# A change to a kernel

A Trainium2 kernel in raw Bass. Each change is traced through the code before it is run; then its result is given, and at the end why.

## The inputs

From the reference program:

~~~python
D_MODEL = 1024
BATCH = 1
SEQ = 256
DEPTH = 1
DEC_BATCH = 8
DEC_SEQ = 1
PAST_LEN = 2048
PAGE_SIZE = 128
HEAD_DIM = 64
D_RWKV = D_MODEL
N_HEADS = D_RWKV // HEAD_DIM
D_DECAY_LORA = 64
D_AAA_LORA = 64
D_GATE_LORA = 128
GN_EPS = 64e-5
D_CONV = D_MODEL
CONV_WIDTH = 31
LN_EPS = 1e-5
N_EXPERTS = 64
N_GROUPS = 8
TOPK_GROUPS = 4
TOP_K = 8
D_EXPERT = 256
D_SHARED = 256
ROUTED_SCALE = 2.5
MOE_BLOCK = 256
RMS_EPS = 1e-6
O_R = 0
O_K = O_R + D_RWKV
O_V = O_K + D_RWKV
O_W = O_V + D_RWKV
O_A = O_W + D_DECAY_LORA
O_G = O_A + D_AAA_LORA
C_RWKV = O_G + D_GATE_LORA
O_GLU = C_RWKV
O_MIX = O_GLU + 2 * D_CONV
C_IN = O_MIX + 2 * D_MODEL
kernel_name = 'rwkv7_conformer_conv_moe_hybrid_step'
~~~

The reference program's inputs, by name, type and shape:

~~~text
x_prompt: float32 [1, 256, 1024]
x_sample: float32 [8, 1, 1024]
state_wkv: float32 [1, 8, 16, 64, 64]
state_shift: float32 [1, 8, 1024]
state_conv: float32 [1, 8, 30, 1024]
norm1_g: float32 [1, 1024]
w_in: float32 [1, 1024, 7424]
mu_shift: float32 [1, 3328]
w0: float32 [1, 1024]
w_decay_up: float32 [1, 64, 1024]
a0: float32 [1, 1024]
a_up: float32 [1, 64, 1024]
g_up: float32 [1, 128, 1024]
k_k: float32 [1, 1024]
k_a: float32 [1, 1024]
r_k: float32 [1, 16, 64]
gn_g: float32 [1, 1024]
gn_b: float32 [1, 1024]
conv_w: float32 [1, 31, 1024]
conv_b: float32 [1, 1024]
cln_g: float32 [1, 1024]
cln_b: float32 [1, 1024]
w_out: float32 [1, 1024, 1024]
norm2_g: float32 [1, 1024]
w_router: float32 [1, 1024, 64]
e_bias: float32 [1, 64]
w_gate: float32 [1, 64, 1024, 256]
w_up: float32 [1, 64, 1024, 256]
w_down: float32 [1, 64, 256, 1024]
ws_gate: float32 [1, 1024, 256]
ws_up: float32 [1, 1024, 256]
ws_down: float32 [1, 256, 1024]
normf_g: float32 [1024]
~~~

## The kernel

This version passes the check below. Parts that the changes do not touch are left out, as marked.

~~~python
import numpy as np
from contextlib import ExitStack
import concourse.bass as bass
from concourse import mybir
F32 = mybir.dt.float32
U32 = mybir.dt.uint32
I32 = mybir.dt.int32
ALU = mybir.AluOpType
ACT = mybir.ActivationFunctionType
AX = mybir.AxisListType
D = 1024
NP = 256
NS = 8
NT = NP + NS
NCOL = NP + 2 * NS
KT = D // 128
NG = 4
CH = 64
NCH = NP // CH
NU = 2 * NCH
CW = 31
NE, FE = 64, 256
SLOTS = 64
MAXPASS = (NT + SLOTS - 1) // SLOTS
GN_EPS, LN_EPS, RMS_EPS = 64e-5, 1e-5, 1e-6
EXP_M05 = float(np.exp(-0.5))
LEVELS = (2, 4, 8, 16, 32)
C_R, C_K, C_V, C_LORA = 0, D, 2 * D, 3 * D
C_GLU_A = 3 * D + 256
C_GLU_B = C_GLU_A + D
C_MIX_A = C_GLU_A + 2 * D
C_MIX_B = C_MIX_A + D
GROUP_SECTIONS = (C_R, C_K, C_V, C_GLU_B, C_GLU_A, C_MIX_A, C_MIX_B)
NSEC = len(GROUP_SECTIONS)
NZ = 2 * NSEC
VECS = ('mu_shift', 'w0', 'a0', 'k_k', 'k_a', 'r_k', 'gn_g', 'gn_b', 'conv_b', 'cln_g', 'cln_b')
VROWS = {'mu_shift': 26}
# ... lines 38 to 41 left out
NVEC = _n
def constants():
# ... lines 44 to 60 left out
    parts['lower_group'] = np.tile((g[None, :] < g[:, None]).reshape(1, 64), (128, 1))
    parts['slot'] = np.tile(np.arange(SLOTS * MAXPASS)[None, :], (128, 1))
# ... lines 63 to 75 left out
CONST_ARRAY, CONST_OFF = constants()
NCONST = CONST_ARRAY.shape[1]
def layer_step(nc, A, out, stop=9):
    ctx = ExitStack()
    with ctx:
        def sb(name, shape, dt=F32):
            return ctx.enter_context(nc.sbuf_tensor(name, shape, dt))
        def sem(name):
            return ctx.enter_context(nc.semaphore(name))
        class Arena:
            def __init__(self, base, start, end):
                self.base, self.at, self.end = base, start, end
            def take(self, *dims):
                n = int(np.prod(dims))
                ap = self.base[:, self.at:self.at + n]
                self.at += n
                assert self.at <= self.end, (self.at, self.end)
                names = 'abcd'[:len(dims)]
                if len(dims) > 1:
                    ap = ap.rearrange(f"p ({' '.join(names)}) -> p {' '.join(names)}",
                                      **{names[i]: dims[i] for i in range(len(dims))})
                return ap
        TOTAL = 53200
# ... lines 99 to 101 left out
        K = {k: const[:, a:b] for k, (a, b) in CONST_OFF.items()}
        ident = K['ident']
        xrow = keep.take(3, D)
        grow = keep.take(D)
        VC = keep.take(NVEC)
        omu = keep.take(26)
        oka = keep.take(KT)
        CWT = keep.take(KT, CW)
        stat = keep.take(16)
        front0 = keep.at
        F = Arena(big, front0, TOTAL)
        C = F.take(KT, NCOL)
        GB = F.take(KT, NCOL)
        MA = F.take(KT, NCOL)
        after_groups0 = F.at
        xT = F.take(KT, NCOL)
        NW = 2
# ... lines 119 to 121 left out
        TW = F.take(NCOL)
        SG = F.take(NCOL)
        zs = F.take(2, NCOL + 1)
        LZ = F.take(3, 2, NCOL)
        DC = F.take(2, NCOL)
        AA = F.take(2, NCOL)
        G = F.take(2, NCOL)
        SB = F.take(2, NCOL)
        GA = F.take(2, NCOL)
        KK = F.take(2, NCOL)
        SQ = F.take(2, NCOL)
        INV = F.take(2, NCOL)
        O = F.take(2, NCOL)
        PP = F.take(2, NCH, CH + 1)
        IP = F.take(2, NCH, CH)
        UU = F.take(2, CW - 1 + NCOL)
        AR = F.take(NU, 2, CH)
        BP = F.take(NU, CH)
        KP = F.take(NU, CH)
# ... lines 141 to 150 left out
        QS = F.take(2, 6, NS)
        QR = F.take(256)
        QV = F.take(6, CH)
        SM = F.take(16, CH)
        SMT = F.take(16, CH)
        SA = F.take(16)
        OS = F.take(16)
        OR = F.take(256)
        SCR = F.take(2, 256)
        SCB = F.take(2, NS, CW)
        SCT = F.take(NS, CW)
        UR = F.take(256)
        QVV = F.take(16)
        SCR8 = F.take(NS)
        zero1 = F.take(1)
        VD = SMT.rearrange("p a b -> p (a b)").rearrange("p (u r n) -> p u r n", u=NU, r=2)
# ... lines 167 to 172 left out
        CD = P2.take(KT, NCOL)
        CS = P2.take(KT, NCOL)
        lnr = P2.take(NCOL)
        hrow_x = P2.take(3, D)
        qd = [nc.dram_tensor(f"qd{g}", (48, 256), F32).ap() for g in range(NG)]
        od = [nc.dram_tensor(f"od{g}", (128, 16), F32).ap() for g in range(NG)]
        ps = [ctx.enter_context(nc.psum_tensor(f"bank{i}", [128, 512], F32)) for i in range(8)]
        ZP, B = ps[0:2], ps[2:8]
# ... lines 181 to 190 left out
        S = {n: sem(n) for n in names}
# ... lines 192 to 195 left out
        def counted(eng):
            cnt = {}
            def note(ins, name):
                cnt[name] = cnt.get(name, 0) + 1
                ins.then_inc(S[name], 1)
            def link(ins, name):
                note(ins, name)
                eng.wait_ge(S[name], cnt[name])
            return note, link
        def wait(eng, name, k):
            if k > 0:
                eng.wait_ge(S[name], k)
        def z_kind(n):
            if n == 0:
                return 'dve'
            if n == 1:
                return 'dve'
            i = (n - 2) % NZ
            return 'act' if i in (6, 7) or i >= 10 else 'dve'
        def z_wait_free(eng, n):
            if n >= 2:
                kind = z_kind(n - 2)
                eng.wait_ge(S[f'z_free_{kind}'], sum(z_kind(m) == kind for m in range(n - 1)))
        vcol = lambda name, j: VC[:, VOFF[name] + j:VOFF[name] + j + 1]
        mucol = lambda i: VC[:, VOFF['mu_shift'] + i:VOFF['mu_shift'] + i + 1]
        w_in = A['w_in'][0].rearrange("(k p) c -> p k c", p=128)
        halves = ((0, 64), (64, 128))
        PASS = NE * SLOTS
        yrows = nc.dram_tensor("yrows", (MAXPASS * PASS, D), F32).ap()
        NSLOT = 4
        ring0 = TOTAL - NSLOT * 3 * 2048
        assert P2.at <= ring0, (P2.at, ring0)
        E = Arena(big, front0, ring0)
        x2p = E.take(3, D)
# ... lines 230 to 240 left out
        NEP = NE + 4
# ... lines 242 to 244 left out
        OH = [E.take(3, SLOTS) for _ in range(2)]
        code, code8, gate8 = E.take(3, NE), E.take(3, 8), E.take(3, 8)
        rowf, rowu = E.take(3, 8), E.take(3, 8).bitcast(U32)
        E8 = E.take(8, NE)
        xeT = [E.take(KT, SLOTS) for _ in range(2)]
        hsg = E.take(2 * SLOTS)
        hT = [E.take(2, SLOTS) for _ in range(2)]
        ye = [E.take(D) for _ in range(4)]
        slot_w = []
        for i in range(NSLOT):
            W_ = Arena(big, ring0 + i * 6144, ring0 + (i + 1) * 6144)
            slot_w.append((W_.take(KT, FE), W_.take(KT, FE), W_.take(2, D)))
        back = big[:, ring0:ring0 + 24 * D].rearrange("p (t j d) -> p t j d", t=3, j=8)
        ps_x, ps_h, ps_y = (ps[0], ps[1]), (ps[2], ps[3]), ((ps[4], ps[5]), (ps[6], ps[7]))
        for n in """wg_in wu_in wd_in""".split():
            for i in range(NSLOT):
                S[f'{n}{i}'] = sem(f'{n}{i}')
        for i in range(4):
            S[f'y_out{i}'] = sem(f'y_out{i}')
        for i in range(5):
            S[f'back_in{i}'] = sem(f'back_in{i}')
        for n in """
          gx_mm ov_out code_ready sum_ready ov_pe ov_act ov_dve sc_ready2 hsg_ready grow_in wr_in h2_ready
          h2std_ready x2_ready x2t_mm x2t_ready rt_mm sc_ready mk_ready pos_mm cnt_ready shg_mm shs_ready
          shh_ready shd_mm shy_ready oh_ready xet_ready h_mm sig_ready ht_ready yx_mm ye_act ye_dve ov_w
          fin_std fin_ready fin_out sp_own rout_ready
        """.split():
            S[n] = sem(n)
        def load_item(sp, part, slot, src):
            dst = slot_w[slot][part]
            if part < 2:
                ap = src.rearrange("(p k) f -> p k f", k=KT)
            else:
                ap = src.rearrange("(j p) d -> p j d", p=128)
            sp.dma_start(dst, ap).then_inc(S[('wg_in', 'wu_in', 'wd_in')[part] + str(slot)], 16)
        def expert_w(part, e):
            name = ('w_gate', 'w_up', 'w_down')[part]
            if isinstance(e, int):
                return A[name][0, e]
            return A[name][0, bass.ds(e, 1)].rearrange("a r c -> (a r) c")
        def moe_sp(sp):
# ... lines 286 to 292 left out
            for e in range(3):
                for part in range(3):
                    load_item(sp, part, e + 1, expert_w(part, e))
            sp.wait_ge(S['x2_ready'], 3)
            sp.dma_start(grow, A['normf_g'].rearrange("(a d) -> a d", a=1).partition_broadcast(128)) \
              .then_inc(S['grow_in'], 16)
            sp.wait_ge(S['shg_mm'], 4)
            load_item(sp, 0, 0, expert_w(0, 3))
            load_item(sp, 1, 0, expert_w(1, 3))
            sp.wait_ge(S['shy_ready'], 6)
            load_item(sp, 2, 0, expert_w(2, 3))
            with sp.Fori(1, NE // 4) as i:
# ... lines 305 to 313 left out
            for c in range(1, MAXPASS):
                with sp.If(count > SLOTS * c):
                    if c == 1:
                        sp.wait_ge(S['yx_mm'], NE)
                    with sp.Fori(0, NE) as e:
                        n = (c - 1) * NE + e
                        if c == 1:
                            with sp.If(e > 0):
                                sp.wait_ge(S['ov_pe'], 3 * n)
                                sp.sem_inc(S['sp_own'], 1)
                        else:
                            sp.wait_ge(S['ov_pe'], 3 * n)
                        for part, name in enumerate(('w_gate', 'w_up', 'w_down')):
                            ap = expert_w(part, e)
                            ap = (ap.rearrange("(p k) f -> p k f", k=KT) if part < 2
                                  else ap.rearrange("(j p) d -> p j d", p=128))
                            sp.dma_start(slot_w[0][part], ap).then_inc(S['ov_w'], 16)
            sp.wait_ge(S['fin_ready'], 3)
            sp.dma_start(out['y_p'][0].rearrange("(t p) d -> p t d", p=128), xrow[:, 0:2, :]).then_inc(S['fin_out'], 16)
            sp.dma_start(out['y_s'][:, 0, :], xrow[0:NS, 2, :]).then_inc(S['fin_out'], 16)
            sp.wait_ge(S['fin_out'], 32)
        TAIL = (0, 2, 1)
        def tile_rows(t):
            return 128 if t < 2 else NS
        def moe_pe(pe, note, mm):
# ... lines 339 to 354 left out
            sw = slot_w[0]
            for j in range(2):
                for part in range(2):
                    if j == 0:
                        pe.wait_ge(S[('wg_in0', 'wu_in0')[part]], 16)
                    for k in range(KT):
                        ins = mm(ps[2 * part + j][:, 0:NT], sw[part][:, k, 128 * j:128 * j + 128], x2T[:, k, :],
                                 k == 0, k == KT - 1)
                    note(ins, 'shg_mm')
            pe.wait_ge(S['mk_ready'], 1)
            for t in range(3):
                for s in range(t + 1):
# ... lines 367 to 373 left out
            for n, (t, h) in enumerate((t, h) for t in range(3) for h in range(2)):
# ... lines 375 to 379 left out
                note(ins, 'shd_mm')
            pe.wait_ge(S['rout_ready'], 1)
            pe.wait_ge(S['shy_ready'], 6)
            def gather_rows(bank, oh):
                for k in range(KT):
                    for t in range(3):
                        r = tile_rows(t)
                        ins = mm(bank[:, SLOTS * k:SLOTS * k + SLOTS], x2p[0:r, t, 128 * k:128 * k + 128],
                                 oh[0:r, t, :], t == 0, t == 2)
                return ins
            def collect(e, b):
                pe.wait_ge(S['oh_ready'], e + 1)
                if not (isinstance(e, int) and e < 2):
                    pe.wait_ge(S['xet_ready'], e - 1)
                note(gather_rows(ps_x[b % 2], OH[b % 2]), 'gx_mm')
            def gate_up(e, i, b):
                s = (b + 1) % 4
                turns = i + (2 if b == 3 else 1)
                pe.wait_ge(S['xet_ready'], e + 1)
                if not (isinstance(e, int) and e < 2):
                    pe.wait_ge(S['ht_ready'], e - 1)
                for part in range(2):
                    pe.wait_ge(S[('wg_in', 'wu_in')[part] + str(s)], 16 * turns)
                    for j in range(2):
                        c = SLOTS * (2 * part + j)
                        for k in range(KT):
                            ins = mm(ps_h[b % 2][:, c:c + SLOTS], slot_w[s][part][:, k, 128 * j:128 * j + 128],
                                     xeT[b % 2][:, k, :], k == 0, k == KT - 1)
                note(ins, 'h_mm')
            def down(e, i, b):
                s = (b + 1) % 4
                turns = i + (2 if b == 3 else 1)
                pe.wait_ge(S['ht_ready'], e + 1)
                pe.wait_ge(S[f'wd_in{s}'], 16 * turns)
                if not (isinstance(e, int) and e < 2):
                    pe.wait_ge(S['ye_act'], e - 1)
                    pe.wait_ge(S['ye_dve'], e - 1)
                for h in range(2):
                    for j in range(2):
                        ins = mm(ps_y[b % 2][h][0:SLOTS, :], hT[b % 2][:, j, :], slot_w[s][2][:, j, 512 * h:512 * h + 512],
                                 j == 0, j == 1)
                note(ins, 'yx_mm')
            def four(i):
                for b in range(4):
                    e = 4 * i + b
                    collect(e + 1, b + 1)
                    gate_up(e, i, b)
                    if b:
                        down(e - 1, i, b - 1)
                    elif not isinstance(i, int):
                        down(e - 1, i - 1, 3)
            collect(0, 0)
            four(0)
            with pe.Fori(1, NE // 4) as i:
                four(i)
            down(NE - 1, NE // 4 - 1, 3)
            pe.wait_ge(S['cnt_ready'], 1)
            count = pe.value_load(cnti[0:1, 0:1])
            for c in range(1, MAXPASS):
                with pe.If(count > SLOTS * c):
                    if c == 1:
                        pe.wait_ge(S['ye_act'], NE)
                        pe.wait_ge(S['ye_dve'], NE)
                    with pe.Fori(0, NE) as e:
                        n = (c - 1) * NE + e + 1
                        pe.wait_ge(S['ov_dve'], 4 * n - 3)
                        gather_rows(ps_x[0], OH[0]).then_inc(S['ov_pe'], 1)
                        pe.wait_ge(S['ov_act'], 3 * n - 2)
                        pe.wait_ge(S['ov_w'], 48 * n)
                        for part in range(2):
                            for j in range(2):
                                cc = SLOTS * (2 * part + j)
                                for k in range(KT):
                                    ins = mm(ps_h[0][:, cc:cc + SLOTS], slot_w[0][part][:, k, 128 * j:128 * j + 128],
                                             xeT[0][:, k, :], k == 0, k == KT - 1)
                        ins.then_inc(S['ov_pe'], 1)
                        pe.wait_ge(S['ov_dve'], 4 * n - 1)
                        for h in range(2):
                            for j in range(2):
                                ins = mm(ps_y[0][h][0:SLOTS, :], hT[0][:, j, :],
                                         slot_w[0][2][:, j, 512 * h:512 * h + 512], j == 0, j == 1)
                        ins.then_inc(S['ov_pe'], 1)
        def moe_act(act, note, link, fn):
            for t in range(3):
# ... lines 464 to 479 left out
            for j in range(2):
                act.wait_ge(S['shg_mm'], 2 * j + 1)
                note(fn(sgs[:, j, :], ps[j][:, 0:NT], ACT.Sigmoid), 'shs_ready')
            def turned(e, b):
                act.wait_ge(S['gx_mm'], e + 1)
                if not (isinstance(e, int) and e < 2):
                    act.wait_ge(S['h_mm'], e - 1)
                note(fn(xeT[b % 2].rearrange("p k n -> p (k n)"), ps_x[b % 2][:, 0:KT * SLOTS], ACT.Copy), 'xet_ready')
            def sigma(e, b):
                act.wait_ge(S['h_mm'], e + 1)
                if not (isinstance(e, int) and e < 1):
                    act.wait_ge(S['ht_ready'], e)
                note(fn(hsg, ps_h[b % 2][:, 0:2 * SLOTS], ACT.Sigmoid), 'sig_ready')
            def store(e, b, turns):
                act.wait_ge(S['yx_mm'], e + 1)
                if not (isinstance(turns, int) and turns < 1):
                    act.wait_ge(S[f'y_out{b % 4}'], 16 * turns)
                note(fn(ye[b % 4][0:SLOTS, 0:512], ps_y[b % 2][0][0:SLOTS, :], ACT.Copy), 'ye_act')
                act.wait_ge(S['ye_act'], e + 1)
                act.wait_ge(S['ye_dve'], e + 1)
                act.dma_start(yrows[bass.ds(e * SLOTS, SLOTS), :], ye[b % 4][0:SLOTS, :]) \
                    .then_inc(S[f'y_out{b % 4}'], 16)
            def four(i):
                for b in range(4):
                    e = 4 * i + b
                    turned(e + 1, b + 1)
                    sigma(e, b)
                    if b:
                        store(e - 1, b - 1, i)
                    elif not isinstance(i, int):
                        store(e - 1, 3, i - 1)
            turned(0, 0)
            four(0)
            with act.Fori(1, NE // 4) as i:
                four(i)
            store(NE - 1, 3, NE // 4 - 1)
            act.wait_ge(S['cnt_ready'], 1)
            count = act.value_load(cnti[0:1, 0:1])
            for c in range(1, MAXPASS):
                with act.If(count > SLOTS * c):
                    if c == 1:
                        act.wait_ge(S['y_out0'], 16 * (NE // 4))
                    with act.Fori(0, NE) as e:
                        n = (c - 1) * NE + e + 1
                        act.wait_ge(S['ov_pe'], 3 * n - 2)
                        fn(xeT[0].rearrange("p k n -> p (k n)"), ps_x[0][:, 0:KT * SLOTS], ACT.Copy) \
                            .then_inc(S['ov_act'], 1)
                        act.wait_ge(S['ov_pe'], 3 * n - 1)
                        fn(hsg, ps_h[0][:, 0:2 * SLOTS], ACT.Sigmoid).then_inc(S['ov_act'], 1)
                        act.wait_ge(S['ov_pe'], 3 * n)
                        fn(ye[0][0:SLOTS, 0:512], ps_y[0][0][0:SLOTS, :], ACT.Copy).then_inc(S['ov_act'], 1)
                        act.wait_ge(S['ov_act'], 3 * n)
                        act.wait_ge(S['ov_dve'], 4 * n)
                        act.dma_start(yrows[bass.ds(e * SLOTS + PASS * c, SLOTS), :], ye[0][0:SLOTS, :]) \
                            .then_inc(S['ov_out'], 16)
                        act.wait_ge(S['ov_out'], 16 * n)
            for n, t in enumerate(TAIL):
                r = tile_rows(t)
# ... lines 538 to 541 left out
        def moe_dve(dve, note, link, v):
            M, AD = ALU.mult, ALU.add
# ... lines 544 to 603 left out
            link(v.tensor_copy(cnti, cntf), 'cnt_ready')
            def onehot(e, b):
                if not (isinstance(e, int) and e < 2):
                    dve.wait_ge(S['gx_mm'], e - 1)
                col = posm[:, :, e:e + 1] if isinstance(e, int) else posm[:, :, bass.ds(e, 1)]
                note(v.tensor_tensor(OH[b % 2], K['slot'][:, 0:SLOTS].unsqueeze(1).broadcast_to([128, 3, SLOTS]),
                                     col.broadcast_to([128, 3, SLOTS]), ALU.is_equal), 'oh_ready')
            onehot(0, 0)
            onehot(1, 1)
            for j in range(2):
                dve.wait_ge(S['shs_ready'], j + 1)
                link(v.tensor_tensor(sgs[:, j, :], sgs[:, j, :], ps[j][:, 0:NT], M), chain)
                dve.wait_ge(S['shg_mm'], 2 * j + 2)
                note(v.tensor_tensor(hsh[:, j, :], sgs[:, j, :], ps[2 + j][:, 0:NT], M), 'shh_ready')
            for n, (t, h) in enumerate((t, h) for t in range(3) for h in range(2)):
# ... lines 619 to 621 left out
                note(v.tensor_tensor(x, x, ps[(4, 5, 6, 1, 2, 3)[n]][0:r, :], AD), 'shy_ready')
            def hidden(e, b):
                dve.wait_ge(S['sig_ready'], e + 1)
                if not (isinstance(e, int) and e < 2):
                    dve.wait_ge(S['yx_mm'], e - 1)
                note(v.tensor_tensor(hsg, hsg, ps_h[b % 2][:, 0:2 * SLOTS], M), 'hsg_ready')
                dve.wait_ge(S['hsg_ready'], e + 1)
                note(v.tensor_tensor(hT[b % 2].rearrange("p j n -> p (j n)"), hsg,
                                     ps_h[b % 2][:, 2 * SLOTS:4 * SLOTS], M), 'ht_ready')
            def take(e, b, turns):
                dve.wait_ge(S['yx_mm'], e + 1)
                if not (isinstance(turns, int) and turns < 1):
                    dve.wait_ge(S[f'y_out{b % 4}'], 16 * turns)
                note(v.tensor_copy(ye[b % 4][0:SLOTS, 512:1024], ps_y[b % 2][1][0:SLOTS, :]), 'ye_dve')
            def four(i):
                for b in range(4):
                    e = 4 * i + b
                    onehot(e + 2, b + 2)
                    hidden(e, b)
                    if b:
                        take(e - 1, b - 1, i)
                    elif not isinstance(i, int):
                        take(e - 1, 3, i - 1)
            four(0)
            for t in range(3):
                link(v.tensor_scalar(code[:, t, :], K['slot'][:, 0:NE], float(SLOTS), 1.0, M, AD), chain)
            link(v.tensor_tensor(code, code, posm[:, :, 0:NE], AD), chain)
# ... lines 649 to 657 left out
                link(v.tensor_reduce(gate8[:, t, :], E8, AX.X, AD), chain)
            link(v.tensor_scalar(rowf, code8, -1.0, None, AD), chain)
            link(v.tensor_copy(rowu, rowf), 'code_ready')
            with dve.Fori(1, NE // 4) as i:
                four(i)
            take(NE - 1, 3, NE // 4 - 1)
            count = dve.value_load(cnti[0:1, 0:1])
            for c in range(1, MAXPASS):
                with dve.If(count > SLOTS * c):
                    if c == 1:
                        dve.wait_ge(S['gx_mm'], NE + 1)
                        dve.wait_ge(S['y_out0'], 16 * (NE // 4))
                    with dve.Fori(0, NE) as e:
                        n = (c - 1) * NE + e + 1
                        v.tensor_tensor(OH[0], K['slot'][:, SLOTS * c:SLOTS * c + SLOTS].unsqueeze(1)
                                        .broadcast_to([128, 3, SLOTS]),
                                        posm[:, :, bass.ds(e, 1)].broadcast_to([128, 3, SLOTS]),
                                        ALU.is_equal).then_inc(S['ov_dve'], 1)
                        dve.wait_ge(S['ov_act'], 3 * n - 1)
                        v.tensor_tensor(hsg, hsg, ps_h[0][:, 0:2 * SLOTS], M).then_inc(S['ov_dve'], 1)
                        dve.wait_ge(S['ov_dve'], 4 * n - 2)
                        v.tensor_tensor(hT[0].rearrange("p j n -> p (j n)"), hsg, ps_h[0][:, 2 * SLOTS:4 * SLOTS], M) \
                            .then_inc(S['ov_dve'], 1)
                        dve.wait_ge(S['ov_pe'], 3 * n)
                        v.tensor_copy(ye[0][0:SLOTS, 512:1024], ps_y[0][1][0:SLOTS, :]).then_inc(S['ov_dve'], 1)
                        dve.wait_ge(S['ov_out'], 16 * n)
            dve.wait_ge(S['grow_in'], 32)
            q = 0
            def finish(n, t):
                r = tile_rows(t)
                dve.wait_ge(S['fin_std'], n + 1)
                link(v.reciprocal(stat[0:r, 6 + t:7 + t], stat[0:r, 3 + t:4 + t]), chain)
                note(v.scalar_tensor_tensor(out=xrow[0:r, t, :], in0=xrow[0:r, t, :], scalar=stat[0:r, 6 + t:7 + t],
                                            in1=grow[0:r, :], op0=M, op1=M), 'fin_ready')
# ... lines 692 to 700 left out
                    finish(n - 1, TAIL[n - 1])
            finish(2, TAIL[2])
        def moe_pool(pool):
            pool.wait_ge(S['code_ready'], 1)
            for b in range(4):
                pool.wait_ge(S[f'y_out{b}'], 16 * (NE // 4))
            pool.wait_ge(S['cnt_ready'], 1)
            count = pool.value_load(cnti[0:1, 0:1])
            for c in range(MAXPASS):
                with pool.If(count > SLOTS * c):
                    with pool.If(count < SLOTS * (c + 1) + 1):
                        if c:
                            pool.wait_ge(S['ov_out'], 16 * NE * c)
                        q = -1
                        for t in TAIL:
                            r = tile_rows(t)
                            for j in range(8):
                                if j == 0 or (j == 4 and t < 2):
                                    q += 1
                                pool.indirect_dma_start(
                                    out=back[0:r, t, j, :], out_offset=None, in_=yrows[0:PASS * (c + 1), :],
                                    in_offset=bass.IndirectOffsetOnAxis(ap=rowu[0:r, t, j:j + 1], axis=0)) \
                                    .then_inc(S[f'back_in{q}'], 16)
# ... lines 724 to 764 left out
            def mm(out_, lhsT, rhs, start=True, stop=True):
                return nc.tensor.matmul(out_, lhsT=lhsT, rhs=rhs, start=start, stop=stop)
# ... lines 767 to 788 left out
            def z_tile(n):
                q = n // 2
                if n % 2 == 0:
                    pe.wait_ge(win_in[q % NW], 16 * (q // NW + 1))
                z_wait_free(pe, n)
                for k in range(KT):
                    ins = mm(ZP[n % 2][:, 0:NCOL], wring[q % NW][:, k, 128 * (n % 2):128 * (n % 2) + 128],
                             xT[:, k, :], k == 0, k == KT - 1)
                note(ins, 'zt_mm')
# ... lines 798 to 805 left out
                def ring_bank():
                    i = ring[0]
                    ring[0] += 1
                    wait(pe, 'tr_free', i - 2)
                    return B[(1, 4, 5)[i % 3]]
# ... lines 811 to 847 left out
                def tr_units(src, h):
                    bank = ring_bank()
                    for u in range(4 * h, 4 * h + 4):
                        ins = nc.tensor.transpose(bank[:, 128 * (u % 4):128 * (u % 4) + 128], src[:, u, :], ident)
                    note(ins, 'tr_mm')
                def tr_v(p):
                    bank = ring_bank()
                    for c in range(NCH):
                        ins = nc.tensor.transpose(
                            bank[:, 128 * c:128 * c + 128],
                            VD[:, NCH * p + c, :, :].rearrange("p r n -> p (r n)"), ident)
                    note(ins, 'tr_mm')
                def tr_samples():
                    bank = ring_bank()
                    for p in range(2):
                        ins = nc.tensor.transpose(bank[0:48, 128 * p:128 * p + 128],
                                                  QS[:, p, :, :].rearrange("p q s -> p (q s)"), ident)
                    note(ins, 'tr_mm')
                def tr_conv_state():
                    pe.wait_ge(scr_in, 16 * (g + 1))
                    bank = ring_bank()
                    for p in range(2):
                        for h in range(2):
                            ins = nc.tensor.transpose(bank[:, 240 * p + 120 * h:240 * p + 120 * h + 120],
                                                      SCR[0:120, h, 128 * p:128 * p + 128], ident[0:120, 0:120])
                    note(ins, 'tr_mm')
                def tr_new_conv():
                    bank = ring_bank()
                    for p in range(2):
                        ins = nc.tensor.transpose(bank[0:46, 128 * p:128 * p + 128], UU[:, p, 256:302], ident)
                    note(ins, 'tr_mm')
# ... lines 879 to 986 left out
            def fn(out_, in_, f, **kw):
                return nc.scalar.activation(out_, in_, f, **kw)
# ... lines 989 to 1012 left out
            def shift_part(n, i):
                act.wait_ge(S['zt_mm'], n + 1)
                note(fn(zs[:, n % 2, 1:NCOL + 1], ZP[n % 2][:, 0:NCOL], ACT.Copy, scale=mucol(i)), 'zs_ready')
# ... lines 1016 to 1025 left out
                def from_ring():
                    i = ring[0]
                    ring[0] += 1
                    act.wait_ge(S['tr_mm'], i + 1)
                    return B[(1, 4, 5)[i % 3]]
# ... lines 1031 to 1050 left out
                def gate_tile(i):
                    act.wait_ge(S['zt_mm'], z0 + i + 1)
                    dst = GA[:, i - 10, :] if i < 12 else GB[:, 2 * g + i - 12, :]
                    note(fn(dst, ZP[(z0 + i) % 2][:, 0:NCOL], ACT.Sigmoid), 'z_free_act')
                def copy_units(dst, h):
                    b = from_ring()
                    note(fn(dst[:, 4 * h:4 * h + 4, :].rearrange("p u n -> p (u n)"), b[:, :], ACT.Copy), 'tr_free')
                def copy_v(p):
                    b = from_ring()
                    bu = b[:, :].rearrange("p (u n) -> p u n", u=NCH)
                    for lo, hi in halves:
                        nc.scalar.activation(V_bd[lo:hi, NCH * p:NCH * p + NCH, lo:hi], bu[lo:hi, :, lo:hi], ACT.Copy)
                    fn(V_st[0:64, NCH * p:NCH * p + NCH, :], bu[0:64, :, 0:64], ACT.Copy)
                    note(fn(V_st[64:128, NCH * p:NCH * p + NCH, :], bu[64:128, :, 64:128], ACT.Copy), 'tr_free')
                def copy_samples():
                    b = from_ring()
                    wait(act, 'qv_sent', 16 * g)
                    note(fn(QR[0:48, :], b[0:48, 0:256], ACT.Copy), 'tr_free')
                def copy_conv_state():
                    b = from_ring()
                    for p in range(2):
                        ins = fn(SCB[:, p, :, 0:CW - 1],
                                 b[:, 240 * p:240 * p + 240].rearrange("p (s w) -> p s w", s=NS), ACT.Copy)
                    note(ins, 'tr_free')
                def copy_new_conv():
                    b = from_ring()
                    wait(act, 'conv_out', 32 * g)
                    note(fn(UR[0:46, :], b[0:46, 0:256], ACT.Copy), 'tr_free')
# ... lines 1079 to 1122 left out
        def _(dve):
            note, link = counted(dve)
            v = nc.vector
            M, AD, SU = ALU.mult, ALU.add, ALU.subtract
# ... lines 1127 to 1143 left out
            def shifted(n, i, dst):
                dve.wait_ge(S['zs_ready'], (n if n < 2 else 2 + 6 * ((n - 2) // NZ) + (n - 2) % NZ) + 1)
                note(v.scalar_tensor_tensor(out=dst, in0=ZP[n % 2][:, 0:NCOL], scalar=omu[:, i:i + 1],
                                            in1=zs[:, n % 2, 0:NCOL], op0=M, op1=AD), 'z_free_dve')
# ... lines 1148 to 1150 left out
            for g in range(NG):
# ... lines 1152 to 1159 left out
                R_, K_, V_ = LZ[:, 0], LZ[:, 1], LZ[:, 2]
# ... lines 1161 to 1223 left out
                def taps():
                    for w in range(CW):
                        for p in range(2):
                            acc, u = C[:, 2 * g + p, 0:NP], UU[:, p, w:w + NP]
                            cw = CWT[:, 2 * g + p, w:w + 1]
                            if w:
                                dve.wait_ge(S['tap'], 62 * g + 2 * w + p - 1)
                            if w == 0:
                                note(v.tensor_scalar(acc, u, cw, col('conv_b', p), M, AD), 'tap')
                            else:
                                note(v.scalar_tensor_tensor(out=acc, in0=u, scalar=cw, in1=acc, op0=M, op1=AD), 'tap')
                            yield
                tap = taps()
                def some_taps(n):
                    for _ in range(n):
                        next(tap, None)
# ... lines 1240 to 1424 left out
_INS = ['x_prompt', 'x_sample', 'state_wkv', 'state_shift', 'state_conv', 'norm1_g', 'w_in', 'mu_shift', 'w0',
# ... lines 1426 to 1428 left out
_OUTS = [('y_p', (1, NP, D)), ('y_s', (NS, 1, D)), ('wkv_p', (1, 1, 16, CH, CH)), ('shift_p', (1, 1, D)),
         ('conv_p', (1, 1, CW - 1, D)), ('wkv_s', (1, NS, 16, CH, CH)), ('shift_s', (1, NS, D)),
         ('conv_s', (1, NS, CW - 1, D))]
def kernel(**inputs):
    import concourse.bacc as _bacc
    from concourse.bass_utils import run_bass_kernel_spmd as _run
    nc = _bacc.Bacc("TRN2", target_bir_lowering=False, num_devices=1)
    arrays = {f"in_{n}": np.ascontiguousarray(inputs[n]) for n in _INS}
    arrays["in_const"] = CONST_ARRAY
    A = {n[3:]: nc.dram_tensor(n, a.shape, F32, kind="ExternalInput").ap() for n, a in arrays.items()}
    out = {n: nc.dram_tensor(f"out_{n}", shape, F32, kind="ExternalOutput").ap() for n, shape in _OUTS}
    layer_step(nc, A, out)
    r = _run(nc, [arrays], core_ids=[0])
    return tuple(r.results[0][f"out_{n}"] for n, _ in _OUTS)
~~~

## The check

Each version is built for the chip and then run in the instruction-level simulator with its race detector on. The run must end, and the outputs must be finite and agree with the reference within bounds. A version can fail by a data race, a semaphore race, a deadlock, NaN or inf, wrong values, a read of memory that it has not written, or a refusal by the build. The simulator fills memory that was never written with NaN and refuses most reads of bytes that still belong to an earlier tile.

## Change 1, to the kernel above

~~~diff
--- before.py
+++ after.py
@@ -202,6 +202,8 @@
                 note(ins, name)
                 eng.wait_ge(S[name], cnt[name])
             return note, link
+        def settle(eng):
+            eng.sem_inc(S['passed'], 1)
         def wait(eng, name, k):
             if k > 0:
                 eng.wait_ge(S[name], k)
@@ -221,6 +223,7 @@
         w_in = A['w_in'][0].rearrange("(k p) c -> p k c", p=128)
         halves = ((0, 64), (64, 128))
         PASS = NE * SLOTS
+        xg = nc.dram_tensor("xg", (NT, D), F32).ap()
         yrows = nc.dram_tensor("yrows", (MAXPASS * PASS, D), F32).ap()
         NSLOT = 4
         ring0 = TOTAL - NSLOT * 3 * 2048
@@ -248,6 +251,8 @@
         E8 = E.take(8, NE)
         xeT = [E.take(KT, SLOTS) for _ in range(2)]
         hsg = E.take(2 * SLOTS)
+        idxu = E.take(4).bitcast(U32)
+        xe = [E.take(D) for _ in range(4)]
         hT = [E.take(2, SLOTS) for _ in range(2)]
         ye = [E.take(D) for _ in range(4)]
         slot_w = []
@@ -255,19 +260,20 @@
             W_ = Arena(big, ring0 + i * 6144, ring0 + (i + 1) * 6144)
             slot_w.append((W_.take(KT, FE), W_.take(KT, FE), W_.take(2, D)))
         back = big[:, ring0:ring0 + 24 * D].rearrange("p (t j d) -> p t j d", t=3, j=8)
-        ps_x, ps_h, ps_y = (ps[0], ps[1]), (ps[2], ps[3]), ((ps[4], ps[5]), (ps[6], ps[7]))
-        for n in """wg_in wu_in wd_in""".split():
+        ps_idx, ps_x, ps_h, ps_y = ps[0], ps[1], (ps[2], ps[3]), ((ps[4], ps[5]), (ps[6], ps[7]))
+        for n in """wgu_in wd_in""".split():
             for i in range(NSLOT):
                 S[f'{n}{i}'] = sem(f'{n}{i}')
         for i in range(4):
+            S[f'gath{i}'] = sem(f'gath{i}')
             S[f'y_out{i}'] = sem(f'y_out{i}')
         for i in range(5):
             S[f'back_in{i}'] = sem(f'back_in{i}')
         for n in """
-          gx_mm ov_out code_ready sum_ready ov_pe ov_act ov_dve sc_ready2 hsg_ready grow_in wr_in h2_ready
-          h2std_ready x2_ready x2t_mm x2t_ready rt_mm sc_ready mk_ready pos_mm cnt_ready shg_mm shs_ready
-          shh_ready shd_mm shy_ready oh_ready xet_ready h_mm sig_ready ht_ready yx_mm ye_act ye_dve ov_w
-          fin_std fin_ready fin_out sp_own rout_ready
+          idx_mm idx_ready xtr_mm x2_out ov_gath passed ov_out code_ready sum_ready ov_pe ov_act ov_dve
+          sc_ready2 hsg_ready grow_in wr_in h2_ready h2std_ready x2_ready x2t_mm x2t_ready rt_mm sc_ready
+          mk_ready pos_mm cnt_ready shg_mm shs_ready shh_ready shd_mm shy_ready oh_ready xet_ready h_mm
+          sig_ready ht_ready yx_mm ye_act ye_dve ov_w fin_std fin_ready fin_out rout_ready
         """.split():
             S[n] = sem(n)
         def load_item(sp, part, slot, src):
@@ -276,7 +282,7 @@
                 ap = src.rearrange("(p k) f -> p k f", k=KT)
             else:
                 ap = src.rearrange("(j p) d -> p j d", p=128)
-            sp.dma_start(dst, ap).then_inc(S[('wg_in', 'wu_in', 'wd_in')[part] + str(slot)], 16)
+            sp.dma_start(dst, ap).then_inc(S[('wgu_in', 'wgu_in', 'wd_in')[part] + str(slot)], 16)
         def expert_w(part, e):
             name = ('w_gate', 'w_up', 'w_down')[part]
             if isinstance(e, int):
@@ -296,6 +302,8 @@
             sp.wait_ge(S['x2_ready'], 3)
             sp.dma_start(grow, A['normf_g'].rearrange("(a d) -> a d", a=1).partition_broadcast(128)) \
               .then_inc(S['grow_in'], 16)
+            sp.dma_start(xg[0:NP, :].rearrange("(t p) d -> p t d", p=128), x2p[:, 0:2, :]).then_inc(S['x2_out'], 16)
+            sp.dma_start(xg[NP:NT, :], x2p[0:NS, 2, :]).then_inc(S['x2_out'], 16)
             sp.wait_ge(S['shg_mm'], 4)
             load_item(sp, 0, 0, expert_w(0, 3))
             load_item(sp, 1, 0, expert_w(1, 3))
@@ -319,10 +327,10 @@
                         n = (c - 1) * NE + e
                         if c == 1:
                             with sp.If(e > 0):
-                                sp.wait_ge(S['ov_pe'], 3 * n)
-                                sp.sem_inc(S['sp_own'], 1)
+                                sp.wait_ge(S['ov_pe'], 4 * n)
+                                settle(sp)
                         else:
-                            sp.wait_ge(S['ov_pe'], 3 * n)
+                            sp.wait_ge(S['ov_pe'], 4 * n)
                         for part, name in enumerate(('w_gate', 'w_up', 'w_down')):
                             ap = expert_w(part, e)
                             ap = (ap.rearrange("(p k) f -> p k f", k=KT) if part < 2
@@ -355,8 +363,8 @@
             sw = slot_w[0]
             for j in range(2):
                 for part in range(2):
-                    if j == 0:
-                        pe.wait_ge(S[('wg_in0', 'wu_in0')[part]], 16)
+                    if j == 0 and part == 0:
+                        pe.wait_ge(S['wgu_in0'], 32)
                     for k in range(KT):
                         ins = mm(ps[2 * part + j][:, 0:NT], sw[part][:, k, 128 * j:128 * j + 128], x2T[:, k, :],
                                  k == 0, k == KT - 1)
@@ -380,26 +388,35 @@
                 note(ins, 'shd_mm')
             pe.wait_ge(S['rout_ready'], 1)
             pe.wait_ge(S['shy_ready'], 6)
-            def gather_rows(bank, oh):
+            def lists(col, oh):
+                for t in range(3):
+                    r = tile_rows(t)
+                    ins = mm(ps_idx[0:SLOTS, col:col + 1], oh[0:r, t, :], K['token'][0:r, t:t + 1], t == 0, t == 2)
+                return ins
+            def rows_over(x):
                 for k in range(KT):
-                    for t in range(3):
-                        r = tile_rows(t)
-                        ins = mm(bank[:, SLOTS * k:SLOTS * k + SLOTS], x2p[0:r, t, 128 * k:128 * k + 128],
-                                 oh[0:r, t, :], t == 0, t == 2)
+                    ins = nc.tensor.transpose(ps_x[:, SLOTS * k:SLOTS * k + SLOTS],
+                                              x[0:SLOTS, 128 * k:128 * k + 128], ident[0:SLOTS, 0:SLOTS])
                 return ins
-            def collect(e, b):
+            def index(e, b):
                 pe.wait_ge(S['oh_ready'], e + 1)
-                if not (isinstance(e, int) and e < 2):
-                    pe.wait_ge(S['xet_ready'], e - 1)
-                note(gather_rows(ps_x[b % 2], OH[b % 2]), 'gx_mm')
+                if not (isinstance(e, int) and e < 4):
+                    pe.wait_ge(S['idx_ready'], e - 3)
+                note(lists(b % 4, OH[b % 2]), 'idx_mm')
+            def turn(e, b, turns):
+                pe.wait_ge(S[f'gath{b % 4}'], 16 * (turns + 1))
+                if not (isinstance(e, int) and e < 1):
+                    pe.wait_ge(S['xet_ready'], e)
+                settle(pe)
+                note(rows_over(xe[b % 4]), 'xtr_mm')
             def gate_up(e, i, b):
                 s = (b + 1) % 4
                 turns = i + (2 if b == 3 else 1)
                 pe.wait_ge(S['xet_ready'], e + 1)
                 if not (isinstance(e, int) and e < 2):
                     pe.wait_ge(S['ht_ready'], e - 1)
+                pe.wait_ge(S[f'wgu_in{s}'], 32 * turns)
                 for part in range(2):
-                    pe.wait_ge(S[('wg_in', 'wu_in')[part] + str(s)], 16 * turns)
                     for j in range(2):
                         c = SLOTS * (2 * part + j)
                         for k in range(KT):
@@ -422,13 +439,16 @@
             def four(i):
                 for b in range(4):
                     e = 4 * i + b
-                    collect(e + 1, b + 1)
+                    index(e + 3, b + 3)
+                    turn(e + 1, b + 1, i if b < 3 else i + 1)
                     gate_up(e, i, b)
                     if b:
                         down(e - 1, i, b - 1)
                     elif not isinstance(i, int):
                         down(e - 1, i - 1, 3)
-            collect(0, 0)
+            for e in range(3):
+                index(e, e)
+            turn(0, 0, 0)
             four(0)
             with pe.Fori(1, NE // 4) as i:
                 four(i)
@@ -442,8 +462,11 @@
                         pe.wait_ge(S['ye_dve'], NE)
                     with pe.Fori(0, NE) as e:
                         n = (c - 1) * NE + e + 1
-                        pe.wait_ge(S['ov_dve'], 4 * n - 3)
-                        gather_rows(ps_x[0], OH[0]).then_inc(S['ov_pe'], 1)
+                        pe.wait_ge(S['ov_dve'], 5 * n - 4)
+                        lists(0, OH[0]).then_inc(S['ov_pe'], 1)
+                        pe.wait_ge(S['ov_gath'], 16 * n)
+                        settle(pe)
+                        rows_over(xe[0]).then_inc(S['ov_pe'], 1)
                         pe.wait_ge(S['ov_act'], 3 * n - 2)
                         pe.wait_ge(S['ov_w'], 48 * n)
                         for part in range(2):
@@ -453,7 +476,7 @@
                                     ins = mm(ps_h[0][:, cc:cc + SLOTS], slot_w[0][part][:, k, 128 * j:128 * j + 128],
                                              xeT[0][:, k, :], k == 0, k == KT - 1)
                         ins.then_inc(S['ov_pe'], 1)
-                        pe.wait_ge(S['ov_dve'], 4 * n - 1)
+                        pe.wait_ge(S['ov_dve'], 5 * n - 1)
                         for h in range(2):
                             for j in range(2):
                                 ins = mm(ps_y[0][h][0:SLOTS, :], hT[0][:, j, :],
@@ -481,10 +504,10 @@
                 act.wait_ge(S['shg_mm'], 2 * j + 1)
                 note(fn(sgs[:, j, :], ps[j][:, 0:NT], ACT.Sigmoid), 'shs_ready')
             def turned(e, b):
-                act.wait_ge(S['gx_mm'], e + 1)
+                act.wait_ge(S['xtr_mm'], e + 1)
                 if not (isinstance(e, int) and e < 2):
                     act.wait_ge(S['h_mm'], e - 1)
-                note(fn(xeT[b % 2].rearrange("p k n -> p (k n)"), ps_x[b % 2][:, 0:KT * SLOTS], ACT.Copy), 'xet_ready')
+                note(fn(xeT[b % 2].rearrange("p k n -> p (k n)"), ps_x[:, 0:KT * SLOTS], ACT.Copy), 'xet_ready')
             def sigma(e, b):
                 act.wait_ge(S['h_mm'], e + 1)
                 if not (isinstance(e, int) and e < 1):
@@ -521,15 +544,15 @@
                         act.wait_ge(S['y_out0'], 16 * (NE // 4))
                     with act.Fori(0, NE) as e:
                         n = (c - 1) * NE + e + 1
-                        act.wait_ge(S['ov_pe'], 3 * n - 2)
-                        fn(xeT[0].rearrange("p k n -> p (k n)"), ps_x[0][:, 0:KT * SLOTS], ACT.Copy) \
+                        act.wait_ge(S['ov_pe'], 4 * n - 2)
+                        fn(xeT[0].rearrange("p k n -> p (k n)"), ps_x[:, 0:KT * SLOTS], ACT.Copy) \
                             .then_inc(S['ov_act'], 1)
-                        act.wait_ge(S['ov_pe'], 3 * n - 1)
+                        act.wait_ge(S['ov_pe'], 4 * n - 1)
                         fn(hsg, ps_h[0][:, 0:2 * SLOTS], ACT.Sigmoid).then_inc(S['ov_act'], 1)
-                        act.wait_ge(S['ov_pe'], 3 * n)
+                        act.wait_ge(S['ov_pe'], 4 * n)
                         fn(ye[0][0:SLOTS, 0:512], ps_y[0][0][0:SLOTS, :], ACT.Copy).then_inc(S['ov_act'], 1)
                         act.wait_ge(S['ov_act'], 3 * n)
-                        act.wait_ge(S['ov_dve'], 4 * n)
+                        act.wait_ge(S['ov_dve'], 5 * n)
                         act.dma_start(yrows[bass.ds(e * SLOTS + PASS * c, SLOTS), :], ye[0][0:SLOTS, :]) \
                             .then_inc(S['ov_out'], 16)
                         act.wait_ge(S['ov_out'], 16 * n)
@@ -604,10 +627,15 @@
             link(v.tensor_copy(cnti, cntf), 'cnt_ready')
             def onehot(e, b):
                 if not (isinstance(e, int) and e < 2):
-                    dve.wait_ge(S['gx_mm'], e - 1)
+                    dve.wait_ge(S['idx_mm'], e - 1)
                 col = posm[:, :, e:e + 1] if isinstance(e, int) else posm[:, :, bass.ds(e, 1)]
                 note(v.tensor_tensor(OH[b % 2], K['slot'][:, 0:SLOTS].unsqueeze(1).broadcast_to([128, 3, SLOTS]),
                                      col.broadcast_to([128, 3, SLOTS]), ALU.is_equal), 'oh_ready')
+            def fetch_rows(e, b):
+                dve.wait_ge(S['idx_mm'], e + 1)
+                if not (isinstance(e, int) and e < 4):
+                    dve.wait_ge(S['xtr_mm'], e - 3)
+                note(v.tensor_copy(idxu[0:SLOTS, b % 4:b % 4 + 1], ps_idx[0:SLOTS, b % 4:b % 4 + 1]), 'idx_ready')
             onehot(0, 0)
             onehot(1, 1)
             for j in range(2):
@@ -636,12 +664,17 @@
             def four(i):
                 for b in range(4):
                     e = 4 * i + b
-                    onehot(e + 2, b + 2)
+                    fetch_rows(e + 3, b + 3)
+                    onehot(e + 4, b + 4)
                     hidden(e, b)
                     if b:
                         take(e - 1, b - 1, i)
                     elif not isinstance(i, int):
                         take(e - 1, 3, i - 1)
+            for e in range(2):
+                fetch_rows(e, e)
+                onehot(e + 2, e + 2)
+            fetch_rows(2, 2)
             four(0)
             for t in range(3):
                 link(v.tensor_scalar(code[:, t, :], K['slot'][:, 0:NE], float(SLOTS), 1.0, M, AD), chain)
@@ -665,7 +698,8 @@
             for c in range(1, MAXPASS):
                 with dve.If(count > SLOTS * c):
                     if c == 1:
-                        dve.wait_ge(S['gx_mm'], NE + 1)
+                        dve.wait_ge(S['idx_mm'], NE + 3)
+                        dve.wait_ge(S['gath0'], 16 * (NE // 4 + 1))
                         dve.wait_ge(S['y_out0'], 16 * (NE // 4))
                     with dve.Fori(0, NE) as e:
                         n = (c - 1) * NE + e + 1
@@ -673,12 +707,14 @@
                                         .broadcast_to([128, 3, SLOTS]),
                                         posm[:, :, bass.ds(e, 1)].broadcast_to([128, 3, SLOTS]),
                                         ALU.is_equal).then_inc(S['ov_dve'], 1)
+                        dve.wait_ge(S['ov_pe'], 4 * n - 3)
+                        v.tensor_copy(idxu[0:SLOTS, 0:1], ps_idx[0:SLOTS, 0:1]).then_inc(S['ov_dve'], 1)
                         dve.wait_ge(S['ov_act'], 3 * n - 1)
                         v.tensor_tensor(hsg, hsg, ps_h[0][:, 0:2 * SLOTS], M).then_inc(S['ov_dve'], 1)
-                        dve.wait_ge(S['ov_dve'], 4 * n - 2)
+                        dve.wait_ge(S['ov_dve'], 5 * n - 2)
                         v.tensor_tensor(hT[0].rearrange("p j n -> p (j n)"), hsg, ps_h[0][:, 2 * SLOTS:4 * SLOTS], M) \
                             .then_inc(S['ov_dve'], 1)
-                        dve.wait_ge(S['ov_pe'], 3 * n)
+                        dve.wait_ge(S['ov_pe'], 4 * n)
                         v.tensor_copy(ye[0][0:SLOTS, 512:1024], ps_y[0][1][0:SLOTS, :]).then_inc(S['ov_dve'], 1)
                         dve.wait_ge(S['ov_out'], 16 * n)
             dve.wait_ge(S['grow_in'], 32)
@@ -701,11 +737,36 @@
                     finish(n - 1, TAIL[n - 1])
             finish(2, TAIL[2])
         def moe_pool(pool):
+            def fetch(x, col, sem_name):
+                pool.indirect_dma_start(out=x[0:SLOTS, :], out_offset=None, in_=xg,
+                                        in_offset=bass.IndirectOffsetOnAxis(ap=idxu[0:SLOTS, col:col + 1], axis=0)) \
+                    .then_inc(S[sem_name], 16)
+            def gather(e, b):
+                pool.wait_ge(S['idx_ready'], e + 1)
+                if not (isinstance(e, int) and e < 4):
+                    pool.wait_ge(S['xtr_mm'], e - 3)
+                settle(pool)
+                fetch(xe[b % 4], b % 4, f'gath{b % 4}')
+            pool.wait_ge(S['x2_out'], 32)
+            for e in range(6):
+                gather(e, e)
+            with pool.Fori(1, NE // 4) as i:
+                for b in range(4):
+                    gather(4 * i + b + 2, b + 2)
+            gather(NE + 2, NE + 2)
             pool.wait_ge(S['code_ready'], 1)
             for b in range(4):
                 pool.wait_ge(S[f'y_out{b}'], 16 * (NE // 4))
             pool.wait_ge(S['cnt_ready'], 1)
             count = pool.value_load(cnti[0:1, 0:1])
+            with pool.If(count > SLOTS):
+                for c in range(1, MAXPASS):
+                    with pool.If(count > SLOTS * c):
+                        with pool.Fori(0, NE) as e:
+                            n = (c - 1) * NE + e + 1
+                            pool.wait_ge(S['ov_dve'], 5 * n - 3)
+                            settle(pool)
+                            fetch(xe[0], 0, 'ov_gath')
             for c in range(MAXPASS):
                 with pool.If(count > SLOTS * c):
                     with pool.If(count < SLOTS * (c + 1) + 1):
~~~

### Trace

1. Hunks in order.
- `settle(eng)`: a `sem_inc` on new semaphore `passed`.
- New DRAM tensor `xg` (264, 1024).
- Arena E gains `idxu` (4 words, U32) and `xe[0..3]` (1024 words each).
- PSUM: `ps_idx`=ps[0], single `ps_x`=ps[1]; `wg_in`/`wu_in` merge into `wgu_in`; new `gath0..3`, `idx_mm`, `idx_ready`, `xtr_mm`, `x2_out`, `ov_gath`.
- `load_item`: parts 0 and 1 both increment `wgu_in{slot}`.
- SP: two stores `x2p` to `xg`; overflow waits become `4 * n`.
- PE: shared expert waits `wgu_in0` 32; `lists`, `rows_over`, `index`, `turn` replace `gather_rows`/`collect`; `gate_up` waits `32 * turns`; new prologue; overflow counts.
- ACT: `turned` waits `xtr_mm`, reads `ps_x`; overflow counts.
- DVE: `onehot` waits `idx_mm`; new `fetch_rows`; new prologue; overflow counts.
- Pool: indirect gathers from `xg` into `xe`.

2. Names. `lists` reads `K['token']`, and the diff does not touch `constants()`. Its printed lines define only `lower_group` and `slot`; the rest is left out, so this is undecided.

3. Space. E grows by 4 + 4096 words, about 16 KiB, below `ring0` = 53200 − 24576 = 28624. The starts and several takes of E are left out, so the total cannot be formed. Semaphores: 4 and 2 removed (`wg_in`/`wu_in` merge, `gx_mm`, `sp_own`), 4 and 6 added, net +4.

4. Range of `onehot`. The last DVE trip has e = 63, so `onehot(67, ·)` reads `posm` column 67. `NEP = NE + 4` = 68 fits that if `posm` has NEP columns; its take is left out.

5. Counts on the main pass.
- `index`: 0..2, then e+3 for e = 0..63, 67 in all. The DVE overflow wait `idx_mm` NE+3 = 67 matches.
- `fetch_rows`: 0, 1, 2, then 3..66, 67 in all.
- `gather`: 0..5; the loop gives 4i+b+2 = 6..65; then 66. `gath0` gets e = 0, 4, …, 64, 17 gathers, matching `16 * (NE // 4 + 1)`.
- `turn`: 0..64. `turn(64)` has b+1 = 4 and turns 16, waiting `gath0` 272, which is reached. `gather(66)` waits `xtr_mm` 63, also reached.

6. Can the pipeline lock? DVE order: onehot 0, 1, fetch 0, onehot 2, fetch 1, onehot 3, fetch 2, then fetch 3, onehot 4, hidden 0. PE order: index 0, 1, 2, turn 0, index 3, turn 1, gate_up 0. `index(2)` needs `oh_ready` 3, given by `onehot(2)`, which needs only `idx_mm` 1. In trip e, `fetch_rows(e+3)` needs `index(e+3)`, which needs `onehot(e+3)` from the previous DVE trip, and `xtr_mm` e, given by turn(e−1). `onehot(e+4)` needs `idx_mm` e+3. No cycle appears.

7. SBUF reuse.
- `OH[b%2]`: `onehot(e)` waits `idx_mm` e−1, so index(e−2) has read it.
- `idxu` column e%4: `fetch_rows(e)` waits `xtr_mm` e−3, that is turn(e−4), which itself waited on `gath` for gather(e−4). The previous index read is finished.
- `xe[e%4]`: `gather(e)` waits `xtr_mm` e−3, so the transposes of e−4 are done.
- `xg`: `pool.wait_ge(S['x2_out'], 32)` is the full count of both stores, issued after `x2_ready` 3.
- `ps_x`: `turn(e)` waits `xet_ready` e, so `turned(e−1)` has emptied the single bank.

8. Merged `wgu_in`. Two DMAs share one semaphore, and the wait is for the whole `32 * turns`. In the printed lines slot 0's next pair is issued after `shg_mm` 4, so the wait for 32 cannot be filled by later loads. The reload loop's waits are left out.

9. First use of ps[0] and ps[1]. The shared expert uses ps[0..6]; the DVE reads of ps[0] precede the `shy_ready` notes, and PE waits `shy_ready` 6 before `index(0)`. That line closes the handover.

10. Bank ps[0] in steady use. The writer is `mm(ps_idx[0:SLOTS, col:col + 1], ...)` on partitions 0..63, column e%4. The reader is `v.tensor_copy(idxu[...], ps_idx[0:SLOTS, b % 4:b % 4 + 1])` on the same partitions. Is the read of column 0 ordered against the write of column 1?
- `index(0)` waits `oh_ready` 1 and increments `idx_mm` to 1.
- `index(1)` waits only `oh_ready` 2. With integer e < 4 it has no `idx_ready` wait. `onehot(1, 1)` was issued before the shared-expert work, so the wait is long satisfied and the three matmuls follow at once.
- `fetch_rows(0)` waits only `idx_mm` 1, then reads column 0.
- Nothing orders `fetch_rows(0)` with the matmuls of `index(1)`: neither waits on the other.
The Trainium skill, "PSUM — Partial Sum Buffer", states that two engines on one bank and quadrant collide even at disjoint columns, and that PSUM must be guarded by bank and quadrant, not by address. Both accesses cover quadrants 0 and 1 of bank 0. This is an unordered PE write against a DVE read.

11. The same pair later. `index(2)` waits `oh_ready` 3, from `onehot(2)`, which DVE issues just before `fetch_rows(1)`; so fetch 1 (column 1) runs beside index 2 (column 2). In the loop `onehot(e+4)` follows `fetch_rows(e+3)` on DVE, and `index(e+4)` waits on that onehot, which separates those two only through DVE queue order. The explicit guard `idx_ready` e−3 covers only the same column, four trips back. The prologue pairs stay open on every schedule.

12. Values in that bank. Each `lists` opens with start, which by the same page clears written-bits but not data. Groups run one after another on PE, so earlier columns keep their indices. Empty slots sum to 0 and gather row 0 of `xg`, which is written and finite. The copy converts fp32 to uint32 into SBUF, reading one PSUM input, a legal form for DVE.

13. Transposes. `x[0:64, 128k:128k+128]` with `ident[0:64, 0:64]` gives [128, 64] fp32; eight fill 512 columns, one bank. Rows 0..63 of `xe` are all written by the gather.

14. Overflow path, run only if `count` > 64. Per trip PE increments 4 (lists, rows_over, gate/up, down), DVE 5, ACT 3. PE waits `5n−4` (OH) and `5n−1` (hT); DVE waits `4n−3`, `5n−2`, `4n`; ACT `4n−2`, `4n−1`, `4n`, `5n`; pool `5n−3` (idxu). All match. At entry, `lists(0, ·)` follows DVE's OH write, and `xe[0]` was last read by turn(64), earlier on PE than the `lists` that the pool chain depends on.

15. `passed` is incremented from three engines and no printed line waits on it, so no wait can be met ambiguously.

16. Weighing. Counts, SBUF reuse and DRAM ordering close. The build risks (`token`, arena end) lie in lines left out and would come first if real, but the printed lines do not show them. The fault shown is the missing order between `index(1)` and `fetch_rows(0)` in bank ps[0], met at the start of the expert pipeline and absent from the semaphore graph on every schedule. The forecast is a PSUM bank conflict reported as a data race; a pass would need the check to go by column alone.

Verdict before the run: it fails with a data race (chance of passing: 27 in 100).

### Result

The version failed with a data race.

~~~text
PsumBankConflict: PSUM bank conflict (core 0): DVE READ(bank0) and the earlier PE WRITE(bank0) both use PSUM bank 0, partitions 0-31, and nothing orders them: the earlier instruction is PE instruction #1675 and engine DVE is only synchronized with PE instructions through #1673.
Prior Instruction I-2459 :  PE Matmult out=[dt.float32@bank0_set+1:[[512, 64], [1, 1]]] in=[dt.float32@big_set+1538:[[53200, 128], [1, 1]], dt.float32@big_set+15154:[[53200, 128], [1, 64]]] start_tensor_calc=False stop_tensor_calc=False tile_size=(128, 64) tile_position=(0, 0) 
Current Instruction I-5949 : DVE TensorCopy wait:S[idx_mm]>=1 out=[dt.uint32@big_set+17234:[[53200, 64], [1, 1]]] in=[dt.float32@bank0_set:[[512, 64], [1, 1]]]  update:S[idx_ready]++1
~~~

## Trying a fix

Step 10 found it: PE #1675 writes `bank0_set+1`, column 1 in `index(1)`, while `fetch_rows(0)` reads column 0 after `idx_mm` 1, synchronized only through #1673. Each `index(e)` after the first must wait for `idx_ready` e, in the prologue and the loop (step 11) alike.

~~~diff
--- before.py
+++ after.py
@@ -401,6 +401,6 @@
             def index(e, b):
                 pe.wait_ge(S['oh_ready'], e + 1)
-                if not (isinstance(e, int) and e < 4):
-                    pe.wait_ge(S['idx_ready'], e - 3)
+                if not (isinstance(e, int) and e < 1):
+                    pe.wait_ge(S['idx_ready'], e)
                 note(lists(b % 4, OH[b % 2]), 'idx_mm')
             def turn(e, b, turns):
~~~

`index(e)` now follows the read in `fetch_rows(e-1)`, and `fetch_rows(e)` still follows `index(e)` through `idx_mm`, so bank 0 alternates. No cycle arises: `index(e)` for e from 2 already needed `onehot(e)`, issued behind that fetch on DVE, and `fetch_rows(0)` needs only `index(0)`. The largest wait is 66 of 67 increments. The overflow entry and left-out reload lines could still hide a second fault, but a pass is likelier. Chance of passing: 77 in 100.

The patched version passed the check.

The pass confirms that the new wait closes the reported pair. It cures the fault, since `index(e)` can no longer overlap `fetch_rows(e - 1)`; it was not run on a chip. The try's "must wait" is too strong for the loop: from e = 4, `index(e)` was already held behind `fetch_rows(e - 1)`, because it waits on `oh_ready` e + 1 from `onehot(e)`, which follows that fetch on DVE. The forecast's "issued behind that fetch" is false for e = 2 and 3: `onehot(2)` precedes `fetch_rows(1)`, and `onehot(3)` precedes `fetch_rows(2)`. Overflow entry has no explicit `idx_ready` wait; its `ov_dve` wait already orders `fetch_rows(66)` before `lists`.

## Why change 1 failed

The rule comes from the Trainium skill, "PSUM — Partial Sum Buffer": two engines on one bank and quadrant collide even at disjoint columns. The passing kernel alternated `ps_x` over two banks, and `collect` waited on `xet_ready` e − 1 before it reused one.

A chip would be harmed when the two overlap (not run): by that page, a collision raises an error and the reader can get wrong data, here gather indices.

The trace in hindsight. Step 10 decided it.

Step 11's second pair, `fetch_rows(1)` beside `index(2)`, was not reported; the repair closes it, since `index(2)` now waits on `idx_ready` 2. The loop pair there, held by DVE queue order, also gains an explicit wait.

Steps 2, 3 and 8 rested in part on left-out lines, and step 4 on the left-out take of `posm`. The failing run got through the build, which settles `K['token']`, the arena end and the semaphore count; the patched version then ran to the end with correct outputs. Step 16's doubt that the check might go by column is settled: it reported two different columns of one bank on partitions 0-31.

To carry over. When several small PE results are packed as columns of one PSUM bank and another engine reads them, order every PE write to that bank and quadrant against every read, not just the reuse of the same column. Check the prologue trips first, where such waits are skipped.
